# A change to a kernel

A Trainium2 kernel in raw Bass. Each change is traced through the code before it is run; then its result is given, and at the end why.

## The inputs

From the reference program:

~~~python
D_MODEL = 1024
BATCH = 1
SEQ = 1024
DEPTH = 2
DEC_BATCH = 8
DEC_SEQ = 1
PAST_LEN = 4096
PAGE_SIZE = 128
N_MIXERS = 2
N_CONV_LAYERS = (DEPTH + 1) // 2
N_ATTN_LAYERS = DEPTH // 2
CONV_WIDTH = 3
N_HEADS = 8
QK_NOPE_DIM = 128
QK_ROPE_DIM = 64
V_HEAD_DIM = 128
Q_LORA_RANK = 384
KV_LORA_RANK = 256
D_FF = 2816
ROPE_THETA = 10000.0
RMS_EPS = 1e-6
Q_BLOCK = 128
N_MOD = 6
ATTN_SCALE = (QK_NOPE_DIM + QK_ROPE_DIM) ** -0.5
kernel_name = 'hybrid_shortconv_mla_convffn_step'
~~~

The reference program's inputs, by name, type and shape:

~~~text
x_prompt: float32 [1, 1024, 1024]
x_sample: float32 [8, 1, 1024]
cache_kv_latent: float32 [1, 320, 128, 256]
cache_k_rope: float32 [1, 320, 128, 64]
state_mixconv: float32 [1, 8, 2, 1024]
state_ffnconv: float32 [2, 8, 2, 2816]
page_table: int32 [8, 32]
c_prompt: float32 [1, 1024]
c_sample: float32 [8, 1024]
mod_w: float32 [2, 1024, 6144]
mod_b: float32 [2, 6144]
norm_mix_pre: float32 [2, 1024]
norm_mix_post: float32 [2, 1024]
norm_ffn_pre: float32 [2, 1024]
norm_ffn_post: float32 [2, 1024]
sc_w_in: float32 [1, 1024, 3072]
sc_conv_w: float32 [1, 3, 1024]
sc_w_out: float32 [1, 1024, 1024]
mla_w_qa: float32 [1, 1024, 384]
mla_qa_norm: float32 [1, 384]
mla_w_qb: float32 [1, 384, 1536]
mla_w_kva: float32 [1, 1024, 320]
mla_kv_norm: float32 [1, 256]
mla_w_kvb: float32 [1, 256, 2048]
mla_w_o: float32 [1, 1024, 1024]
ffn_w_in: float32 [2, 1024, 5632]
ffn_conv_w: float32 [2, 3, 2816]
ffn_conv_b: float32 [2, 2816]
ffn_w_out: float32 [2, 2816, 1024]
~~~

## The kernel

This version passes the check below. Parts that the changes do not touch are left out, as marked.

~~~python
from contextlib import ExitStack, contextmanager
import numpy as np
import concourse.bass as bass
from concourse import mybir
F32 = mybir.dt.float32
F32R = mybir.dt.float32r
BF16 = mybir.dt.bfloat16
I32 = mybir.dt.int32
ALU = mybir.AluOpType
ACT = mybir.ActivationFunctionType
AX = mybir.AxisListType
P = 128
D = 1024
KD = D // P
TP = 1024
NS = 8
T = TP + NS
# ... lines 18 to 20 left out
UC, NU = T // 3, 3
PL = TP - (NU - 1) * UC
RB = UC // 4
# ... lines 24 to 39 left out
class Block:
    def __init__(self, slot, done, before, kt, loads):
        self.slot, self.done, self.before, self.kt, self.loads = slot, done, before, kt, loads
def block_plan():
    last, loads = [0] * 9, [0] * 9
    blocks, first = [], {}
    def add(stage, slots, kts, dmas=None):
        first[stage] = len(blocks)
        for n, (s, kt) in enumerate(zip(slots, kts)):
            loads[s] += 16 * (dmas[n] if dmas else 1)
            blocks.append(Block(s, len(blocks) + 1, last[s], kt, loads[s]))
            last[s] = len(blocks)
    resident = [5, 6, 7, 8, 0, 1, 2, 3]
    after = [4, 5] + [n % 5 for n in range(2 * KF - 2 + NU * KD * len(PARTS22))]
# ... lines 54 to 62 left out
    return blocks, first
# ... lines 64 to 88 left out
def build(nc, ins, outs):
# ... lines 90 to 107 left out
    WB = KD * P * 4
    A_H = arena(2 * KD * T4)
    A_U = arena(38528)
# ... lines 111 to 117 left out
    h_hi = at("h_hi", [P, KD, T], A_H, F32R)
    h_lo = at("h_lo", [P, KD, T], A_H + KD * T4, F32R)
# ... lines 120 to 123 left out
    w_lo = [at(f"w_lo{i}", [P, KD, P], o, F32R) for i, o in enumerate(slots_at)]
    w_hi = [at(f"w_hi{i}", [P, KD, P], o + WB, F32R) for i, o in enumerate(slots_at)]
# ... lines 126 to 131 left out
    xc = at("xc", [P, KD, UC], A_U)
# ... lines 133 to 265 left out
    assert off <= A_C
    y_tok = [at(f"y_tok{i}{z}", [P, KD, T], A_H + z * KD * T4)[:, :, i * P:(i + 1) * P] for i in range(2) for z in range(2)]
    with ExitStack() as ctx:
        ps = ctx.enter_context(nc.psum_tensor("ps", [P, 8, 512], F32))
        def bank(b):
            return ps[:, b, :]
        def upset(s):
            return ps[:, 3 * s:3 * s + NU, 0:UC]
        rs, stat_b = ps[:, 2, 0:UC], ps[0:RB, 2, UC:UC + 4]
        def chunked(ap):
            return ap.rearrange("p (c n) -> p c n", c=NU)
        def sem(name):
            return ctx.enter_context(nc.semaphore(name))
        const_ready = sem("const_ready")
        vec_in, c_loaded, mix_loaded, ffn_loaded = sem("vec_in"), sem("c_loaded"), sem("mix_loaded"), sem("ffn_loaded")
        x_loaded, xs_loaded, state_out = sem("x_loaded"), sem("xs_loaded"), sem("state_out")
        csil_ready = sem("csil_ready")
        setup_t, setup_e = sem("setup_t"), sem("setup_e")
        xt_t, xt_e = sem("xt_t"), sem("xt_e")
        mod_loaded = [sem("mod_loaded0"), sem("mod_loaded1")]
        mod_mm, mrow_e = sem("mod_mm"), sem("mrow_e")
        mod_t, mod_done = sem("mod_t"), sem("mod_done")
        raw_ready = [sem(f"raw_ready{i}") for i in range(9)]
        hi_ready, w_ready, w_done = sem("hi_ready"), sem("w_ready"), sem("w_done")
        a_e, mul_done, conv_done, act_done = sem("a_e"), sem("mul_done"), sem("conv_done"), sem("act_done")
        g_ready, g_out = sem("g_ready"), [sem("g_out0"), sem("g_out1")]
        gh_ready, gl_ready = sem("gh_ready"), sem("gl_ready")
        tail_ready, tail_t_done, tail_e, tail_out = sem("tail_ready"), sem("tail_t_done"), sem("tail_e"), sem("tail_out")
        act_in, ah_ready, al_ready = [sem(f"act_in{n}") for n in range(3)], sem("ah_ready"), sem("al_ready")
        o_mm, o_e = sem("o_mm"), sem("o_e")
        so_added, sx_ready, sx_added = sem("so_added"), sem("sx_ready"), sem("sx_added")
        stat_ready, var_ready, root_ready = sem("stat_ready"), sem("var_ready"), sem("root_ready")
# ... lines 298 to 303 stand in the diff
        qc_mm, m1_e = sem("qc_mm"), sem("m1_e")
        ssm_ready, statm_ready = sem("ssm_ready"), sem("statm_ready")
        varm_ready, rootm_ready = sem("varm_ready"), sem("rootm_ready")
        lat_r, kpe_r, kh_r, kl_r = sem("lat_r"), sem("kpe_r"), sem("kh_r"), sem("kl_r")
        qn_t, qn_h, qn_r = sem("qn_t"), sem("qn_h"), sem("qn_r")
        wn_h, wn_r, wr_h, wr_r = sem("wn_h"), sem("wn_r"), sem("wr_h"), sem("wr_r")
        nope_mm, nope_e = sem("nope_mm"), sem("nope_e")
        rp_mm, rp_free, rp_add, rp_h, rp_r = sem("rp_mm"), sem("rp_free"), sem("rp_add"), sem("rp_h"), sem("rp_r")
        vk_mm, vk_e, ql_mm, qlat_r = sem("vk_mm"), sem("vk_e"), sem("ql_mm"), sem("qlat_r")
        tok_t, tok_e, tok_out = sem("tok_t"), sem("tok_e"), [sem("tok_out0"), sem("tok_out1")]
        s_mm, nm_ready, e_ready, p_ready = sem("s_mm"), sem("nm_ready"), sem("e_ready"), sem("p_ready")
        p_t_mm, p_t_e, pv_mm, pv_e = sem("p_t_mm"), sem("p_t_e"), sem("pv_mm"), sem("pv_e")
        head_out = [sem("head_out0"), sem("head_out1")]
        ptab_in, rows_ready = sem("ptab_in"), sem("rows_ready")
        pg_in = [sem(f"pg_in{u}") for u in range(6)]
        sn_mm, dec_ready, kt_mm, kt_ea, kt_ed = sem("sn_mm"), sem("dec_ready"), sem("kt_mm"), sem("kt_ea"), sem("kt_ed")
        sc_mm, top_ready, de_ready = sem("sc_mm"), sem("top_ready"), sem("de_ready")
        et_mm, et_e, dpv, op_e = sem("et_mm"), sem("et_e"), sem("dpv"), sem("op_e")
        cmb_pe, cmb_dve, cmb_act = sem("cmb_pe"), sem("cmb_dve"), sem("cmb_act")
        wv_in, ov_mm, ov_e, ov_out = sem("wv_in"), sem("ov_mm"), sem("ov_e"), sem("ov_out")
        yt_mm, yt_ea, yt_ed = sem("yt_mm"), sem("yt_ea"), sem("yt_ed")
        y_out = [sem(f"y_out{i}") for i in range(4)]
        ORD = [7, 0, 6, 1, 5, 2, 4, 3]
        UNITS = H * KT_TOK
        PV_AFTER = {2: 3, 3: 0, 6: 2, 7: 1}
        def q_tile(n):
            return ORD[n % KT_TOK]
        def turn_items(n):
            return sum(q_tile(u) // 4 + 1 for u in range(n))
        def values_before(n):
            return sum(u % KT_TOK in PV_AFTER for u in range(n))
        def score_ps(n):
# ... lines 336 to 341 left out
        def up_cols(c):
            return slice(c * UC, (c + 1) * UC)
# ... lines 344 to 349 left out
        blocks, first = block_plan()
        UP0 = {"sc": 0, "f0": KD, "f1": KD + KF}
        DOWN = ["so", "d0", "op", "d1"]
# ... lines 353 to 368 left out
        def down_block(d, c, m, n):
            b = first[DOWN[d]]
            return blocks[b + m] if d % 2 == 0 else blocks[b + (c * KD + m) * 3 + n]
        def o_ready(d, c, m):
# ... lines 373 to 375 left out
            return w_done, k.done
# ... lines 377 to 382 left out
        def act_at(d, c, k0, k1):
            if d % 2 == 0:
                if c == 0:
                    return act8_hi[:, k0:k1, :], act8_lo[:, k0:k1, :], act8_raw[:, k0:k1, :]
                q, cols = k0, up_cols(c)
            elif c == 0:
                return act_hi[:, k0:k1, :], act_lo[:, k0:k1, :], act_raw[:, k0:k1, :]
            elif c == 1 and k0 < 16:
                q, cols = k0 % 8, up_cols(1 + k0 // 8)
            elif c == 2 and k0 >= 16:
                q, cols = k0 - 16, up_cols(2)
# ... lines 394 to 397 left out
            return h_hi[:, q:q + n, cols], h_lo[:, q:q + n, cols], h_raw[:, q:q + n, cols]
        def y_tiles(c):
            last = (2 * P, UC - 2 * P) if c < NU - 1 else (2 * P, PL - 2 * P)
            return [(0, P), (P, P), last] + ([(PL, NS)] if c == NU - 1 else [])
# ... lines 402 to 407 left out
        def _(sp):
            def load(n, src):
                k = blocks[n]
                wait(sp, w_done, k.before)
                sp.dma_start(w_raw[k.slot][:, 0:k.kt, :], src).then_inc(raw_ready[k.slot], 16)
# ... lines 413 to 456 left out
            for f in range(KD):
                for u, c in enumerate((D, 2 * D, 0)):
                    n = 3 * f + u
                    if n == 4:
                        sp.wait_ge(h_ready, NU)
# ... lines 462 to 469 left out
            k = blocks[n1 + 2]
            wait(sp, w_done, k.before)
            for half in range(2):
                sp.dma_start(w_raw[k.slot][:, :, half * DR:(half + 1) * DR], src[:, :, KR:KR + DR]
                             ).then_inc(raw_ready[k.slot], 16)
            load(n1 + 3, block_cols(w_qa, 0))
            sp.wait_ge(h_ready, 3 * NU)
# ... lines 477 to 504 left out
            sp.dma_start(act_d[NU - 1, :, 0:H, PL:UC], ovs[:]).then_inc(ov_out, 16)
# ... lines 506 to 508 left out
        def _(pool):
# ... lines 510 to 526 left out
            pool.tensor_scalar(rows16[:], rows16[:], 8, None, ALU.mult).then_inc(rows_ready, 1)
# ... lines 528 to 549 left out
            def load_x(d, c):
                pool.dma_start(xc[:], x_d[c]).then_inc(xc_in, 16)
            def store_x(d, c):
                pool.wait_ge(x_new, 24 * d + KD * (c + 1))
                pool.dma_start(x_d[c], xc[:]).then_inc(x_out, 16)
            def down_moves(d):
                if d == 1 or d == 3:
                    k = down_block(d, 0, KD - 1, 0)
                    pool.wait_ge(w_done, k.done)
                    load_act(d, 2)
                    k = down_block(d, 0, KD - 1, 2)
                    pool.wait_ge(w_done, k.done)
# ... lines 562 to 566 left out
                pool.wait_ge(h_ready, NU * (d + 1) + 1)
                load_x(d, 1)
                if d == 1:
                    k = down_block(d, 1, KD - 1, 1)
                    pool.wait_ge(w_done, k.done)
                    load_act(d, 5)
                store_x(d, 1)
                pool.wait_ge(h_ready, NU * (d + 1) + 2)
# ... lines 575 to 577 left out
            for c in range(NU):
                pool.dma_start(x_d[c], xT[:, :, up_cols(c)]).then_inc(x_saved, 16)
# ... lines 580 to 637 left out
            for c in range(NU):
                for t0, n in y_tiles(c):
                    pool.wait_ge(yt_ea, yt + 1)
                    pool.wait_ge(yt_ed, yt + 1)
                    dst = y_sample if t0 == PL and c == NU - 1 else y_prompt[c * UC + t0:c * UC + t0 + n, :]
# ... lines 643 to 646 left out
                    if yt == 3:
                        k = down_block(3, 1, KD - 1, 1)
                        pool.wait_ge(w_done, k.done)
# ... lines 650 to 657 left out
        def _(act):
            split = [0]
            def hi_to(n):
                while split[0] <= min(n, len(blocks) - 1):
                    k = blocks[split[0]]
                    act.wait_ge(raw_ready[k.slot], k.loads)
                    act.activation(w_hi[k.slot][:, 0:k.kt, :], w_raw[k.slot][:, 0:k.kt, :], ACT.Copy
# ... lines 665 to 696 left out
            def h_round(j, m, u, b):
                c = j % NU
                act.wait_ge(u_ready, KD * j + m + 1)
                if m == 0 and c == NU - 1:
                    act.activation(h_hi[:, :, TP:T], u[:, :, PL:UC], ACT.Copy)
                n = UC if c < NU - 1 else PL
                act.activation(h_hi[:, m, c * UC:c * UC + n], u[:, m, 0:n], ACT.Identity, bias=b[:, m, 0:1]
# ... lines 704 to 708 left out
            for c in range(NU):
                for m in range(KD):
                    square_x(c, m, xT[:, :, up_cols(c)], sqs)
# ... lines 712 to 740 left out
            def down8(d):
                b = first[DOWN[d]]
                l = d // 2
                j0 = NU * (d + 1)
                B = mod(l, 3)
# ... lines 746 to 757 left out
                for c in (1, 2):
# ... lines 759 to 762 left out
                    for m in range(KD):
                        square_x(j0 + c - 1, m, xc, sqx)
# ... lines 765 to 771 left out
                    for m in range(KD):
                        h_round(j0 + c - 1, m, xc, B)
# ... lines 774 to 778 left out
                for m in range(KD):
                    square_x(j0 + 2, m, xc, sqx)
                hi_to(b + KD + 3)
                root(q_post(d, 2) + 1)
                for m in range(KD):
                    h_round(j0 + 2, m, xc, B)
# ... lines 785 to 790 left out
            def down22(d):
                b = first[DOWN[d]]
                l = d // 2
                j0 = NU * (d + 1)
                more = d < 3
                B = mod(1, 0)
                act.preload_act_table(ACT.Sqrt)
                yt = 0
                for c in range(NU):
                    for m in range(KD):
# ... lines 801 to 811 left out
                        if m == 1 and c:
                            if more:
                                square_x(j0 + c - 1, 0, xc, sqx)
                            out_tile(d, c, 0)
                            for k in range(1, KD if more else 0):
                                square_x(j0 + c - 1, k, xc, sqx)
                        if m == 2 and c and more:
                            root(q_post(d, c - 1) + 1)
                        if m == 3 and c and more:
                            for k in range(KD):
                                h_round(j0 + c - 1, k, xc, B)
# ... lines 823 to 831 left out
                if more:
                    for m in range(KD):
                        square_x(j0 + 2, m, xc, sqx)
                    hi_to(i0 + 5)
                    root(q_post(d, 2) + 1)
                    for m in range(KD):
                        h_round(j0 + 2, m, xc, B)
# ... lines 839 to 845 left out
            def conv_in(stage, f, n, parity):
                k = blocks[n]
                act.wait_ge(w_done, k.done)
                wait(act, conv_done, UP0[stage] + f)
                act.activation(chunked(a_sb[:, 2:2 + T]), upset(parity), ACT.Copy).then_inc(a_e, 1)
# ... lines 851 to 882 left out
            def m1_done(n):
                act.wait_ge(w_done, blocks[n1 + n].done)
            hi_to(n1 + 3)
            for m in range(KC):
                m1_done(m)
                act.activation(chunked(latn[:, m, :]), upset(m), ACT.Copy)
                act.activation(chunked(sqm[m][:]), upset(m), ACT.Square).then_inc(m1_e, 1)
            hi_to(n1 + 4)
            m1_done(2)
            act.activation(chunked(kpe[:]), upset(0), ACT.Copy).then_inc(m1_e, 1)
# ... lines 893 to 897 left out
            def q_part(c, m):
# ... lines 899 to 904 left out
                elif m == 0:
                    act.wait_ge(ssm_ready, c // 2 + 1)
                act.activation(q_raw[:, m, up_cols(c)], bank(3 * ((c + 1) % 2) + m)[:, 0:UC], ACT.Copy)
                act.activation(sqm[(c + 1) % 2][:, m * UC:(m + 1) * UC], bank(3 * ((c + 1) % 2) + m)[:, 0:UC],
                               ACT.Square).then_inc(m1_e, 1)
            def q_round(c):
                act.wait_ge(qn_t, c + 1)
                act.activation(qn_hi[:, :, up_cols(c)], q_raw[:, :, up_cols(c)], ACT.Copy).then_inc(qn_h, 1)
            def nope_out(n):
                c, h = n // H, n % H
                act.wait_ge(nope_mm, n + 1)
                act.activation(qno[:, h, up_cols(c)], bank(n % 6)[:, 0:UC], ACT.Copy, scale=SCALE).then_inc(nope_e, 1)
# ... lines 917 to 1027 left out
        def _(dve):
# ... lines 1029 to 1035 left out
            def lo_to(n):
                while split[0] <= min(n, len(blocks) - 1):
                    k = blocks[split[0]]
                    dve.wait_ge(hi_ready, k.done)
                    dve.tensor_tensor(w_lo[k.slot][:, 0:k.kt, :], w_raw[k.slot][:, 0:k.kt, :],
                                      w_hi[k.slot][:, 0:k.kt, :].bitcast(F32), ALU.subtract
# ... lines 1042 to 1051 left out
            def taps(b, kt, w, dst):
                state = bank(b)[:, 0:kt * 2 * NS].rearrange("p (m b k) -> p m b k", m=kt, b=NS)
                for k, out in ((0, dst), (1, ptmp[:, 0:kt, :])):
                    step(dve.tensor_tensor(out, state[:, :, :, k],
                                           w[:, k * kt:(k + 1) * kt].unsqueeze(2).to_broadcast([P, kt, NS]), ALU.mult))
# ... lines 1057 to 1077 left out
                return modv[:, (l * MODS + kind) * KD:(l * MODS + kind + 1) * KD, :]
            def gain(n, l):
                return v_norm[:, (2 * n + l) * KD:(2 * n + l + 1) * KD].unsqueeze(2).to_broadcast([P, KD, MLANES])
            for l in range(2):
                for s in range(2):
                    step(dve.scalar_tensor_tensor(mod(l, 3 * s + 1), mod(l, 3 * s + 1), 1.0, gain(2 * s, l),
                                                  ALU.add, ALU.mult))
                    step(dve.tensor_tensor(mod(l, 3 * s + 2), mod(l, 3 * s + 2), gain(2 * s + 1, l), ALU.mult))
            settle()
            def newton(k, sem_):
                dst, v, w = t_inv[:, 0:k], t_var[:, 0:k], t_root[:, 0:k]
                step(dve.reciprocal(dst, w))
                settle()
                step(dve.tensor_tensor(w, dst, v, ALU.mult))
                settle()
                step(dve.scalar_tensor_tensor(w, w, -0.5, dst, ALU.mult, ALU.mult))
                settle()
                dve.scalar_tensor_tensor(dst, w, 1.5, dst, ALU.add, ALU.mult).then_inc(sem_, 1)
            def inv_root(q):
                dve.wait_ge(stat_ready, q)
                dve.tensor_scalar(t_var[:, 0:4], stat_b, 1.0 / D, EPS, ALU.mult, ALU.add).then_inc(var_ready, 1)
                dve.wait_ge(root_ready, q)
                newton(4, inv_ready)
            def rs_in(q):
                dve.wait_ge(rs_ready, q)
            def add_squares(n, m, dst, tiles, sem_):
                wait(dve, sem_, n + m - 1)
                dve.tensor_tensor(dst[:], (tiles[0] if m == 1 else dst)[:], tiles[m % 2][:], ALU.add).then_inc(sem_, 1)
            def add_x(j, m, tiles):
                dve.wait_ge(sx_ready, KD * j + m + 1)
                add_squares(7 * j, m, ss_x, tiles, sx_added)
            def add_o(d, c, m):
# ... lines 1110 to 1116 stand in the diff
                settle()
                step(dve.tensor_tensor(u[:, :, PL:UC], tmp_s[:], B[:, :, 1:MLANES], ALU.add))
                settle()
            def modulate(j, x, u, A, B):
                c = j % NU
                n = UC
                if c == NU - 1:
                    n = PL
                    modulate_s(j, x, u, A, B)
# ... lines 1126 to 1132 stand in the diff
                    dve.wait_ge(hh_ready, KD * j + m + 1)
                    if c == NU - 1 and m == 0:
                        dve.tensor_tensor(h_lo[:, :, TP:T], u[:, :, PL:UC], h_hi[:, :, TP:T].bitcast(F32), ALU.subtract)
                    cols = slice(c * UC, c * UC + n)
                    ins = dve.scalar_tensor_tensor(h_lo[:, m, cols], u[:, m, 0:n], B[:, m, 0:1],
# ... lines 1138 to 1143 stand in the diff
                    settle()
                    step(dve.tensor_tensor(tmp_s[:], tmp_s[:], rs[:, PL:UC].unsqueeze(1).to_broadcast([P, KD, NS]),
                                           ALU.mult))
                    settle()
                    dve.wait_ge(xc_in, 16 * (NU * d + c + 1))
                    step(dve.tensor_tensor(xc[:, :, PL:UC], xc[:, :, PL:UC], tmp_s[:], ALU.add))
            def scale_tiles(d, c, G, ms):
                n = UC if c < NU - 1 else PL
                t = 24 * d + KD * c
                for m in ms:
                    dve.scalar_tensor_tensor(o_sb[:, m, 0:n], o_sb[:, m, 0:n], G[:, m, 0:1], rs[:, 0:n],
                                             ALU.mult, ALU.mult).then_inc(t_done, 1)
                dve.wait_ge(xc_in, 16 * (NU * d + c + 1))
                for m in ms:
                    dve.wait_ge(t_done, t + m + 1)
                    dve.tensor_tensor(xc[:, m, 0:n], xc[:, m, 0:n], o_sb[:, m, 0:n], ALU.add).then_inc(x_new, 1)
            dve.wait_ge(xt_e, 2 * (KT_TOK + 1))
            for c in range(NU):
                for m in range(1, KD):
                    add_x(c, m, sqs)
                inv_root(c + 1)
                rs_in(c + 1)
                modulate(c, xT[:, :, up_cols(c)], u8, mod(0, 1), mod(0, 0))
                if c == 0:
                    lo_to(1)
                h_low(c, u8, mod(0, 0), range(KD))
            def act_lo_group(d, i):
                c, k0, k1 = groups_of(d)[i]
                hi, lo, raw = act_at(d, c, k0, k1)
                dve.wait_ge(ah_ready, AL0[DOWN[d]] + i + 1)
                dve.tensor_tensor(lo, raw, hi.bitcast(F32), ALU.subtract).then_inc(al_ready, 1)
            def q_post(d, c):
# ... lines 1176 to 1178 left out
            def down8(d, kt, t0):
                b, l, j0 = first[DOWN[d]], d // 2, NU * (d + 1)
                G, A, B = mod(l, 2), mod(l, 4), mod(l, 3)
# ... lines 1182 to 1193 left out
                        add_o(d, 0, m - 1)
                for c in (1, 2):
                    add_o(d, c - 1, KD - 1)
                    inv_root(q_post(d, c - 1))
                    rs_in(q_post(d, c - 1))
                    scale_tiles(d, c - 1, G, range(4))
                    if c == 2:
                        lo_to(b + KD + 1)
                    scale_tiles(d, c - 1, G, range(4, KD))
                    for m in range(1, KD):
                        add_x(j0 + c - 1, m, sqx)
                    for m in range(1, 4):
                        add_o(d, c, m)
                    inv_root(q_post(d, c - 1) + 1)
                    rs_in(q_post(d, c - 1) + 1)
                    x_stored(d, c - 1)
                    modulate(j0 + c - 1, xc, xc, A, B)
                    for m in (4, 5):
                        add_o(d, c, m)
                    h_low(j0 + c - 1, xc, B, range(KD))
                    add_o(d, c, 6)
                    if c == 2:
                        lo_to(b + KD + 2)
                add_o(d, 2, KD - 1)
                inv_root(q_post(d, 2))
                rs_in(q_post(d, 2))
                scale_o(d, 2, G)
                scale_tiles(d, 2, G, range(4))
                scale_tiles(d, 2, G, range(4, KD))
                for m in range(1, KD):
                    add_x(j0 + 2, m, sqx)
                lo_to(b + KD + 3)
# ... lines 1226 to 1233 stand in the diff
                    dve.wait_ge(y_out[yt % 4], 16 * (yt // 4))
                dve.tensor_copy(y_tok[yt % 4][0:n, 4:KD, :], bank((1, 4)[yt % 2])[0:n, :].rearrange("p (k n) -> p k n", k=4)
                                ).then_inc(yt_ed, 1)
            def down22(d, t0):
                b, j0 = first[DOWN[d]], NU * (d + 1)
                l = d // 2
                more = d < 3
                G, A, B = mod(l, 5), mod(1, 1), mod(1, 0)
                yt = 0
                for c in range(NU):
                    for m in range(KD):
                        i0 = b + (c * KD + m) * 3
                        if m == 0 and c:
                            add_o(d, c - 1, KD - 1)
                        if m >= 2:
                            add_o(d, c, m - 1)
                        lo_to(i0 + 3)
                        if m == 0 and c:
                            act_lo_group(d, 3 * c - 1)
                            inv_root(q_post(d, c - 1))
                        lo_to(i0 + 4)
                        if m == 1 and c:
                            rs_in(q_post(d, c - 1))
                            scale_tiles(d, c - 1, G, range(4))
                            scale_tiles(d, c - 1, G, range(4, KD))
                            for k in range(1, KD if more else 0):
                                add_x(j0 + c - 1, k, sqx)
                        if m == 2 and c and more:
                            inv_root(q_post(d, c - 1) + 1)
                            x_stored(d, c - 1)
                        if m == 3 and c and more:
                            rs_in(q_post(d, c - 1) + 1)
                            modulate(j0 + c - 1, xc, xc, A, B)
                        if m == 4 and c and more:
                            h_low(j0 + c - 1, xc, B, range(KD))
                        if m in (5, 6) and c < 2:
                            act_lo_group(d, 3 * c + m - 5)
                        if m in (3, 4, 5) and c and not more:
                            y_out_tile(yt, y_tiles(c - 1)[m - 3][1])
                            yt += 1
                        if c < 2 or m < KD - 1:
                            lo_to(i0 + 5)
                        if m == 0 and not c:
                            tails_out(KF, t0)
                add_o(d, 2, KD - 1)
                inv_root(q_post(d, 2))
                rs_in(q_post(d, 2))
                scale_o(d, 2, G)
                scale_tiles(d, 2, G, range(4))
                scale_tiles(d, 2, G, range(4, KD))
                if more:
                    for m in range(1, KD):
                        add_x(j0 + 2, m, sqx)
                    lo_to(i0 + 5)
# ... lines 1288 to 1295 stand in the diff
                        yt += 1
            def conv(stage, j, taps_w, kt, prev):
                w = [taps_w[:, j + k * kt:j + k * kt + 1] for k in range(3)]
                step(dve.tensor_copy(tail[:, j, :], a_sb[:, 2 + TP - 2:2 + T]))
                step(dve.tensor_scalar(y_sb[:, 0:TP], a_sb[:, 0:TP], w[0], None, ALU.mult))
                step(dve.tensor_copy(y_sb[:, TP:T], prev[:, j, :]))
                settle()
                step(dve.scalar_tensor_tensor(y_sb[:, 0:TP], a_sb[:, 1:1 + TP], w[1], y_sb[:, 0:TP],
                                              ALU.mult, ALU.add))
                settle()
                dve.scalar_tensor_tensor(y_sb[:], a_sb[:, 2:2 + T], w[2], y_sb[:], ALU.mult, ALU.add
                                         ).then_inc(conv_done, 1)
            def tails_out(kt, t0):
                if kt == KF:
                    dve.wait_ge(g_out[0], 8 * (UP0["f0" if t0 == 2 else "f1"] + KF))
                for g in range(-(-kt // 4)):
                    n = min(4, kt - 4 * g)
                    dve.wait_ge(tail_t_done, t0 + g + 1)
                    dve.tensor_copy(tail_t[:, g * 4 * P:(g * 4 + n) * P], bank([0, 1, 3, 4][g % 4])[0:TAIL, 0:n * P]
                                    ).then_inc(tail_e, 1)
            def gate(stage, f, n, parity):
                k = blocks[n]
                dve.wait_ge(w_done, k.done)
                wait(dve, g_out[f % 2], 8 * UP0[stage] + 16 * (f // 2))
                dve.tensor_tensor(chunked(g_sb[f % 2][:]), chunked(y_sb[:]), upset(parity), ALU.mult).then_inc(g_ready, 1)
            def gate_low(stage, f, hi, lo):
                dve.wait_ge(gh_ready, UP0[stage] + f + 1)
                dve.tensor_tensor(lo[:, f, :], g_sb[f % 2][:, 0:UC], hi[:, f, :].bitcast(F32), ALU.subtract
                                  ).then_inc(gl_ready, 1)
            def conv_start(h):
                dve.wait_ge(h_ready, h)
                step(dve.memset(a_sb[:, 0:2], 0.0))
# ... lines 1328 to 1331 left out
            for f in range(KD):
# ... lines 1333 to 1339 left out
                k = blocks[b + 1]
                dve.wait_ge(w_done, k.done)
                dve.tensor_tensor(chunked(a_sb[:, 2:2 + T]), chunked(a_sb[:, 2:2 + T]), upset(1 - f % 2), ALU.mult
# ... lines 1343 to 1375 left out
            def rsqrt_m(n, src, dim):
                k = src.shape[1]
                dve.wait_ge(statm_ready, n)
                dve.tensor_scalar(t_var[:, 0:k], src, 1.0 / dim, EPS, ALU.mult, ALU.add).then_inc(varm_ready, 1)
# ... lines 1380 to 1388 left out
            for k in range(KC):
                ins = dve.scalar_tensor_tensor(chunked(latn[:, k, :]), chunked(latn[:, k, :]), v_kvn[:, k:k + 1],
                                               ps[:, 5:8, 0:UC], ALU.mult, ALU.mult)
# ... lines 1392 to 1397 left out
            def q_norm(c):
                cols, s2 = up_cols(c), sqm[(c + 1) % 2]
# ... lines 1400 to 1403 left out
                for k in range(KQ):
                    ins = dve.scalar_tensor_tensor(q_raw[:, k, cols], q_raw[:, k, cols], v_qan[:, k:k + 1],
                                                   bank(6 + c % 2)[:, 0:UC], ALU.mult, ALU.mult)
# ... lines 1407 to 1420 left out
            step(dve.tensor_tensor(rope_c[:], kpe[:], tabC[:], ALU.mult))
            for g in range(4):
                o = 32 * (g ^ 1)
                step(dve.tensor_tensor(rope_s[o:o + 32, :], kpe[32 * g:32 * g + 32, :], tabS[32 * g:32 * g + 32, :],
                                       ALU.mult))
# ... lines 1426 to 1432 left out
            for i in range(H // 2):
                dve.wait_ge(rp_mm, i + 1)
                step(dve.scalar_tensor_tensor(chunked(rope_c[:]), upset(0), SCALE, chunked(tabC[:]),
                                              ALU.mult, ALU.mult))
                for g in range(4):
                    o = 32 * (g ^ 1)
                    step(dve.scalar_tensor_tensor(chunked(rope_s[o:o + 32, :]), upset(0)[32 * g:32 * g + 32],
                                                  SCALE, chunked(tabS[32 * g:32 * g + 32, :]), ALU.mult, ALU.mult))
# ... lines 1441 to 1473 left out
            def norm(n):
# ... lines 1475 to 1478 left out
                dve.tensor_scalar(p_sb(n)[:, 0:nk], p_sb(n)[:, 0:nk], st[:, 2, n % 4:n % 4 + 1], None, ALU.mult
# ... lines 1480 to 1496 left out
            step(dve.tensor_tensor(sq_now[:], bank(6)[0:NS, 0:NS * H].rearrange("p (b h) -> p b h", h=H),
                                   eye.unsqueeze(2).to_broadcast([NS, NS, H]), ALU.mult))
# ... lines 1499 to 1532 left out
            step(dve.tensor_tensor(wden[:, 0:4, :], wgt[:, 0:4, :], cm[:, 1, :, 0:H], ALU.mult))
# ... lines 1534 to 1539 left out
            step(dve.tensor_tensor(w_pad[:, :, 0:H], wgt[:, 0:4, :], low.unsqueeze(1).to_broadcast([NS, 4, H]), ALU.mult))
            step(dve.tensor_tensor(wden[:, 0, :], wgt[:, 4, :], low, ALU.mult))
            settle()
            dve.sem_inc(cmb_dve, 1)
            step(dve.tensor_tensor(e_diag[:], eye.unsqueeze(2).to_broadcast([NS, NS, H]),
                                   wden[:, 0, :].unsqueeze(1).to_broadcast([NS, NS, H]), ALU.mult))
            dve.wait_ge(cmb_pe, 2)
            step(dve.tensor_tensor(comb[:], sel[:].unsqueeze(1).to_broadcast([P, NS, H]),
                                   bank(2)[:, 0:NS].unsqueeze(2).to_broadcast([P, NS, H]), ALU.mult))
# ... lines 1549 to 1557 left out
        def _(pe):
# ... lines 1559 to 1609 left out
                ins.then_inc(mod_t, 1)
            mod_product(0)
            mod_product(1)
            mod_turn(0)
            mod_product(0)
            mod_turn(1)
            mod_product(1)
            mod_turn(0)
            with loop(pe, 2 * MODS - 2, {mods[0]: 16, mods[1]: 16, evacs: 2, turns: 2}):
                mod_product(0)
                mod_turn(1)
                mod_product(1)
                mod_turn(0)
            mod_turn(1)
            def token_sums(out, src):
                for t in range(src.shape[1] // RB):
                    ins = pe.matmul(out[:, t:t + 1], src[:, t * RB:(t + 1) * RB], ones[:, 0:1], start=True, stop=True,
                                    skip_group_check=True)
                return ins
            def spread(out, k0):
                for t in range(4):
                    ins = pe.matmul(out[:, t * RB:(t + 1) * RB], t_inv[:, k0 + t:k0 + t + 1].to_broadcast([RB, P]),
                                    ident[0:RB, 0:RB], start=True, stop=True, skip_group_check=True)
                return ins
            def stat_x(q, j):
                pe.wait_ge(sx_added, 7 * (j + 1))
                wait(pe, var_ready, q - 1)
                token_sums(stat_b, ss_x).then_inc(stat_ready, 1)
            def stat_o(q, d, c):
                pe.wait_ge(so_added, 7 * (NU * d + c + 1))
                wait(pe, var_ready, q - 1)
                token_sums(stat_b, ss_o).then_inc(stat_ready, 1)
# ... lines 1642 to 1648 stand in the diff
                    pe.wait_ge(u_ready, KD * (NU * (d + 1) + c))
                else:
                    pe.wait_ge(t_done, 24 * d + KD * c)
                spread(rs, 0).then_inc(rs_ready, 1)
            def q_post(d, c):
                return NU + 6 * d + (2 * c if d < 3 else c) + 1
            for c in range(NU):
                stat_x(c + 1, c)
                pe.wait_ge(inv_ready, c + 1)
                wait(pe, u_ready, KD * c)
                spread(rs, 0).then_inc(rs_ready, 1)
            def product(n, o, c, between=None):
                k = blocks[n]
                for t in range(KD):
                    pe.matmul(o, w_hi[k.slot][:, t, :], h_hi[:, t, up_cols(c)], start=t == 0, stop=False)
                    pe.matmul(o, w_hi[k.slot][:, t, :], h_lo[:, t, up_cols(c)], start=False, stop=False)
                    ins = pe.matmul(o, w_lo[k.slot][:, t, :], h_hi[:, t, up_cols(c)], start=False, stop=t == KD - 1)
                    if between and t in between:
                        between[t]()
                return ins
            def up_part(n, s, cs, between=None):
                k = blocks[n]
                pe.wait_ge(w_ready, k.done)
                for c in cs:
                    ins = product(n, upset(s)[:, c, :], c, between)
                    if c == NU - 1:
                        ins.then_inc(w_done, 1)
            def out_tile(d, c, m, between):
                parts = parts_of(d)
                prev = o_before(d, c, m)
                if prev is not None:
                    pe.wait_ge(o_e, 24 * d + prev + 1)
                o = bank(o_tile(d, c, m))[:, 0:UC]
                for n, (k0, k1) in enumerate(parts):
# ... lines 1683 to 1692 left out
                    for t in range(k1 - k0):
                        pe.matmul(o, w_hi[k.slot][:, t, :], hi[:, t, :], start=k0 + t == 0, stop=False)
                        pe.matmul(o, w_hi[k.slot][:, t, :], lo[:, t, :], start=False, stop=False)
                        ins = pe.matmul(o, w_lo[k.slot][:, t, :], hi[:, t, :], start=False, stop=k0 + t == parts[-1][1] - 1)
                        if k0 + t in between:
                            between[k0 + t]()
                    if d % 2 or c == NU - 1:
                        ins.then_inc(w_done, 1)
# ... lines 1701 to 1710 left out
            def y_turn(yt, t0, n):
                for half in range(2):
                    wait(pe, (yt_ea, yt_ed)[half], yt - 1)
                    for k in range(4):
                        ins = trans(bank(((0, 3), (1, 4))[half][yt % 2])[0:n, k * P:(k + 1) * P],
                                    xc[:, 4 * half + k, t0:t0 + n])
                    ins.then_inc(yt_mm, 1)
            def down(d, kt, nt, t0):
                yt = 0
                for c in range(NU):
                    for m in range(KD):
                        if m == 0 and c == 1 and kt:
                            pe.wait_ge(tail_e, t0 - (-kt // 4))
                        q, j = q_post(d, c - 1), NU * (d + 1) + c - 1
                        between = {}
                        if c and d % 2 == 0:
                            between = {0: {5: lambda: stat_o(q, d, c - 1)}, 1: {0: lambda: spread_o(q, d, c - 1)},
                                       4: {4: lambda: stat_x(q + 1, j)}, 5: {0: lambda: spread_x(q + 1, d, c - 1)}}.get(m, {})
                        elif c and m == 0:
                            between = {15: lambda: stat_o(q, d, c - 1), 20: lambda: spread_o(q, d, c - 1)}
                        elif c and d < 3 and m == 2:
                            between = {15: lambda: stat_x(q + 1, j), 20: lambda: spread_x(q + 1, d, c - 1)}
                        out_tile(d, c, m, between)
                        if c == 0 and m == 0 and kt:
                            tails(kt, nt, t0)
                        if d == 3 and c and m in (2, 3, 4):
                            if m == 2:
                                pe.wait_ge(x_new, 24 * d + KD * c)
                            y_turn(yt, *y_tiles(c - 1)[m - 2])
                            yt += 1
                if d == 3:
                    stat_o(q_post(d, 2), d, 2)
                    spread_o(q_post(d, 2), d, 2)
                    pe.wait_ge(x_new, 24 * d + KD * NU)
                    for t, n in y_tiles(2):
                        y_turn(yt, t, n)
                        yt += 1
            def ahead(d, a, v):
                h = NU * (d + 1)
                pe.wait_ge(h_ready, h + 2)
                wait(pe, o_e, 24 * d + 16 + 4)
                q = q_post(d, 2)
                up_part(a, 0, [0], {3: lambda: stat_o(q, d, 2), 7: lambda: spread_o(q, d, 2)})
                up_part(a, 0, [1])
# ... lines 1755 to 1763 stand in the diff
                up_part(b, 0, [c])
                up_part(b + 1, 1, [c])
            pe.wait_ge(a_e, 1)
            up_part(b + 2, 0, range(NU))
            for f in range(1, KD):
                p, n = f % 2, b + 3 * f
                pe.wait_ge(mul_done, f)
                up_part(n, p, range(NU))
                pe.wait_ge(g_ready, f)
                up_part(n + 1, 1 - p, range(NU))
                pe.wait_ge(a_e, f + 1)
                up_part(n + 2, p, range(NU))
            down(0, KD, 1, 0)
            def ffn(l):
                b, u0 = first[f"f{l}"], UP0[f"f{l}"]
                ahead(2 * l, b, b + 1)
                for f in range(1, KF):
                    pe.wait_ge(a_e, u0 + f)
                    up_part(b + 2 * f, 0, range(NU))
                    pe.wait_ge(g_ready, u0 + f)
                    up_part(b + 2 * f + 1, 1, range(NU))
                down(2 * l + 1, KF, 2 + l, 2 + 6 * l)
            ffn(0)
            n1 = first["m1"]
            ahead(1, n1, n1 + 1)
            pe.wait_ge(m1_e, 1)
            up_part(n1 + 2, 0, range(NU))
            def spread_m(n):
                pe.wait_ge(invm_ready, n)
                if n == 1:
                    for c in range(NU):
                        ins = spread(bank(5 + c)[:, 0:UC], 4 * c)
                else:
                    pe.wait_ge(lat_r, 1)
                    wait(pe, qn_t, n - 3)
                    ins = spread(bank(6 + n % 2)[:, 0:UC], 0)
# ... lines 1800 to 1802 left out
            def q_stat(c):
                pe.wait_ge(ssm_ready, c + 2)
                pe.wait_ge(varm_ready, c + 1)
                token_sums(bank(6 + c % 2)[0:RB, UC:UC + 4], rsm[:, up_cols(c)]).then_inc(statm_ready, 1)
            def q_product(c, m):
                k = blocks[n1 + 3 + m]
# ... lines 1809 to 1812 left out
                elif c == 1:
# ... lines 1814 to 1820 left out
                else:
                    ins.then_inc(w_done, 1)
# ... lines 1823 to 1830 left out
            def nope(n):
# ... lines 1832 to 1839 left out
                for k in range(KQ):
                    o = bank(n % 6)[:, 0:UC]
                    pe.matmul(o, wn_hi[:, k, h, :], qn_hi[:, k, up_cols(c)], start=k == 0, stop=False)
                    pe.matmul(o, wn_hi[:, k, h, :], qn_lo[:, k, up_cols(c)], start=False, stop=False)
                    ins = pe.matmul(o, wq_lo[:, k, h, 0:DN], qn_hi[:, k, up_cols(c)], start=False, stop=k == KQ - 1)
# ... lines 1845 to 1851 left out
            def rope_pair(i):
# ... lines 1853 to 1857 left out
                for c in range(NU):
                    for k in range(KQ):
                        o = upset(0)[:, c, :]
                        pe.matmul(o, wr_hi[:, k, i, :], qn_hi[:, k, up_cols(c)], start=k == 0, stop=False)
                        pe.matmul(o, wr_hi[:, k, i, :], qn_lo[:, k, up_cols(c)], start=False, stop=False)
                        ins = pe.matmul(o, wr_lo[:, k, i, :], qn_hi[:, k, up_cols(c)], start=False, stop=k == KQ - 1)
# ... lines 1864 to 2070 left out
def kernel(**inputs):
# ... lines 2072 to 2074 left out
    arrays, ins, outs = {}, [], []
    for name in _INS:
# ... lines 2077 to 2079 left out
        elif name == "x_sample":
# ... lines 2081 to 2090 left out
~~~

## The check

Each version is built for the chip and then run in the instruction-level simulator with its race detector on. The run must end, and the outputs must be finite and agree with the reference within bounds. A version can fail by a data race, a semaphore race, a deadlock, NaN or inf, wrong values, a read of memory that it has not written, or a refusal by the build. The simulator fills memory that was never written with NaN and refuses most reads of bytes that still belong to an earlier tile.

## Change 1, to the kernel above

~~~diff
--- before.py
+++ after.py
@@ -298,6 +298,7 @@
         inv_ready, rs_ready, invm_ready, rsm_ready = sem("inv_ready"), sem("rs_ready"), sem("invm_ready"), sem("rsm_ready")
         xc_in, t_done, x_new, x_out = sem("xc_in"), sem("t_done"), sem("x_new"), sem("x_out")
         u_ready, hh_ready, h_ready = sem("u_ready"), sem("hh_ready"), sem("h_ready")
+        hk_ready = sem("hk_ready")
         dve_step = sem("dve_step")
         x_saved = sem("x_saved")
         tab_in, wq_in, kvv_in, kvk_in = sem("tab_in"), sem("wq_in"), sem("kvv_in"), sem("kvk_in")
@@ -1110,7 +1111,7 @@
                 if m:
                     dve.wait_ge(o_e, 24 * d + KD * c + m + 1)
                     add_squares(7 * (NU * d + c), m, ss_o, sq, so_added)
-            def modulate_s(j, x, u, A, B):
+            def modulate_s(j, x, u, A, B, rs=rs):
                 step(dve.tensor_tensor(tmp_s[:], x[:, :, -NS:], A[:, :, 1:MLANES], ALU.mult))
                 settle()
                 step(dve.tensor_tensor(tmp_s[:], tmp_s[:], rs[:, PL:UC].unsqueeze(1).to_broadcast([P, KD, NS]), ALU.mult))
@@ -1126,7 +1127,7 @@
                 for m in range(KD):
                     dve.scalar_tensor_tensor(u[:, m, 0:n], x[:, m, 0:n], A[:, m, 0:1], rs[:, 0:n], ALU.mult, ALU.mult
                                              ).then_inc(u_ready, 1)
-            def h_low(j, u, B, ms):
+            def h_low(j, u, B, ms, tile_sem=None):
                 c = j % NU
                 n = UC if c < NU - 1 else PL
                 for m in ms:
@@ -1138,6 +1139,18 @@
                                                    h_hi[:, m, cols].bitcast(F32), ALU.add, ALU.subtract)
                     if m == KD - 1:
                         ins.then_inc(h_ready, 1)
+                    elif tile_sem is not None:
+                        ins.then_inc(tile_sem, 1)
+            def last_h(d, A, B):
+                j = NU * (d + 2) - 1
+                rs = bank(7)[:, 0:UC]
+                modulate_s(j, xc, xc, A, B, rs)
+                for m in range(KD + 1):
+                    if m < KD:
+                        dve.scalar_tensor_tensor(xc[:, m, 0:PL], xc[:, m, 0:PL], A[:, m, 0:1], rs[:, 0:PL], ALU.mult, ALU.mult
+                                                 ).then_inc(u_ready, 1)
+                    if m:
+                        h_low(j, xc, B, [m - 1], hk_ready)
             def scale_o(d, c, G):
                 if c == NU - 1:
                     step(dve.tensor_tensor(tmp_s[:], o_sb[:, :, PL:UC], G[:, :, 1:MLANES], ALU.mult))
@@ -1226,8 +1239,7 @@
                 inv_root(q_post(d, 2) + 1)
                 rs_in(q_post(d, 2) + 1)
                 x_stored(d, 2)
-                modulate(j0 + 2, xc, xc, A, B)
-                h_low(j0 + 2, xc, B, range(KD))
+                last_h(d, A, B)
             def y_out_tile(yt, n):
                 dve.wait_ge(yt_mm, 2 * yt + 2)
                 if yt >= 4:
@@ -1288,8 +1300,7 @@
                     inv_root(q_post(d, 2) + 1)
                     rs_in(q_post(d, 2) + 1)
                     x_stored(d, 2)
-                    modulate(j0 + 2, xc, xc, A, B)
-                    h_low(j0 + 2, xc, B, range(KD))
+                    last_h(d, A, B)
                 else:
                     for _, n in y_tiles(2):
                         y_out_tile(yt, n)
@@ -1642,7 +1653,7 @@
             def spread_x(q, d, c):
                 pe.wait_ge(inv_ready, q)
                 pe.wait_ge(t_done, 24 * d + KD * (c + 1))
-                spread(rs, 0).then_inc(rs_ready, 1)
+                spread(rs if c < NU - 1 else bank(7)[:, 0:UC], 0).then_inc(rs_ready, 1)
             def spread_o(q, d, c):
                 pe.wait_ge(inv_ready, q)
                 if d < 3 or c == 0:
@@ -1755,9 +1766,19 @@
                 up_part(v, 1, [0])
                 up_part(v, 1, [1], {3: lambda: stat_x(q + 1, h + 2)})
                 spread_x(q + 1, d, 2)
-                pe.wait_ge(h_ready, h + 3)
-                up_part(a, 0, [2])
-                up_part(v, 1, [2])
+                c = NU - 1
+                for t in range(KD):
+                    if t < KD - 1:
+                        pe.wait_ge(hk_ready, (KD - 1) * d + t + 1)
+                    else:
+                        pe.wait_ge(h_ready, h + 3)
+                    for n, s in ((a, 0), (v, 1)):
+                        k, o = blocks[n], upset(s)[:, c, :]
+                        pe.matmul(o, w_hi[k.slot][:, t, :], h_hi[:, t, up_cols(c)], start=t == 0, stop=False)
+                        pe.matmul(o, w_hi[k.slot][:, t, :], h_lo[:, t, up_cols(c)], start=False, stop=False)
+                        ins = pe.matmul(o, w_lo[k.slot][:, t, :], h_hi[:, t, up_cols(c)], start=False, stop=t == KD - 1)
+                        if t == KD - 1:
+                            ins.then_inc(w_done, 1)
             b = first["sc"]
             for c in range(NU):
                 pe.wait_ge(h_ready, c + 1)
~~~

### Trace

1. The hunks in order.
- H1: new semaphore `hk_ready`.
- H2: `modulate_s` takes `rs` as a parameter, default `ps[:, 2, 0:UC]` (bank 2).
- H3: `h_low` gains `tile_sem`; tiles m < 7 increment it, tile 7 still increments `h_ready`.
- H4: new `last_h(d, A, B)`: reads `rs = bank(7)[:, 0:UC]`, interleaves the scaling of `xc` (`u_ready`) with `h_low` one tile behind (`hh_ready`, `hk_ready`, `h_ready`).
- H5, H6: `down8` and `down22` call `last_h` in place of `modulate` and `h_low` for chunk 2.
- H7: `spread_x` writes bank 7 when c = 2.
- H8: `ahead` replaces two `up_part(..., [2])` calls by a loop over t that feeds `upset(0)[:, 2, :]` and `upset(1)[:, 2, :]`, waiting on `hk_ready` or `h_ready`, and increments `w_done`.

2. Numbers. T = 1032, UC = 344, PL = 1024 − 688 = 336, NS = 8, RB = 86. `upset(0)` is banks 0 to 2, `upset(1)` banks 3 to 5. So H8 writes bank 2 (block a) and bank 5 (block v), columns 0:344. Bank 2 is also the old `rs`, with `stat_b` at columns 344:348. `last_h` runs for d = 0, 2 (`down8`) and d = 1 (`down22`, `more`); `ahead` runs with d = 0, 1, 2 in that order. `j = NU*(d+2) − 1` gives 5, 8, 11, equal to `j0 + 2` = 3(d+1)+2.

3. Counts of `hk_ready`. Each `last_h` calls `h_low` with m−1 = 0..7; seven calls increment `hk_ready`, the eighth `h_ready`. Totals are 7, 14, 21 after d = 0, 1, 2. PE waits `7*d + t + 1`: d = 0 gives 1..7, d = 1 gives 8..14, d = 2 gives 15..21. At t = 7 it waits `h_ready >= h + 3` = 6, 9, 12, the same value as before. Only DVE increments it, one per instruction. `u_ready` still gets 8 per call, and `w_done` gets one for a, then one for v, as the removed `up_part` calls gave at c = 2. All counts agree.

4. Can the interleave deadlock? For d = 0, j = 5: DVE scales tile 0 (`u_ready` 41), scales tile 1 (42), then waits `hh_ready >= KD*j + 0 + 1` = 41. ACT's `h_round(5, 0)` waits `u_ready >= 41`, already issued. Last trip m = 8: no scaling, wait `hh_ready >= 48`, needing `u_ready >= 48` from trip m = 7. Before its rounds ACT runs `hi_to(b + KD + 3)` and `root`, neither moved. PE waits only on DVE increments that follow `rs_in`, which `spread_x` supplies just ahead of the loop. No cycle forms.

5. Are PE's reads of `h_hi` and `h_lo` ordered? At t, PE reads `[:, t, 688:1032]`. Columns 688:1024 of `h_lo` tile t are written by the instruction carrying the increment, after `dve.wait_ge(hh_ready, KD*j + m + 1)`, which covers `h_hi` tile t. Columns 1024:1032 of all tiles are written once: by ACT at m = 0 ahead of the round's second activation, and by DVE's `tensor_tensor(h_lo[:, :, TP:T], ...)` directly ahead of the tile 0 instruction. The increment line of `h_round` is left out. The Trainium skill (PSUM — Partial Sum Buffer) states that the ScalarE and VectorE queues are strict FIFO and that an engine-attached increment fires on completion; the sample write sits ahead of the instruction that takes `hk_ready` to 7d+1, which PE passes at t = 0. Tiles t+1.. still being written are disjoint from tile t.

6. Why bank 7, and does bank 2 now collide? PE starts writing bank 2 at t = 0 while DVE still scales tiles 2..7. With `rs` in bank 2 that would be overwritten; both H4 reads (`modulate_s(..., rs)` and `rs[:, 0:PL]`) use bank 7, and H7 writes it for c = 2, reached only from `ahead`, since `down` calls `spread_x` with c−1 ∈ {0, 1}. Remaining bank 2 users: `scale_tiles` reads the old `rs`, closed by `pe.wait_ge(t_done, 24*d + KD*(c+1))` in `spread_x` (24, 48, 72), with `scale_o` ahead of it on DVE. The read of `stat_b` in `inv_root(q+1)` precedes `inv_ready`, closed by `pe.wait_ge(inv_ready, q)`. DVE's `h_low` touches SBUF only, so bank 2 is PE's alone.

7. Bank 5. It held an out tile of chunk 2 at most. PE passed `so_added >= 7*(3d+3)` in `stat_o(q, d, 2)`, whose last add waits `o_e >= 24d + 16 + 7 + 1` = 24d + 24. Every out tile of the stage is evacuated before the loop.

8. Accumulation flags. Two groups are now open together, a in bank 2 and v in bank 5. The same page says a first matmul clears written-bits only in the bank holding its output, so the groups do not disturb each other. Each has `start=t == 0` on its first matmul and `stop` at t = 7. No `token_sums` or `spread` runs inside the loop, so nothing else starts in bank 2 while it is open.

9. Is bank 7 free when `spread_x` writes it? By step 7 all out tiles are evacuated, whichever banks `o_tile` uses; its body is left out. Tail transposes are read from banks 0, 1, 3, 4. The write covers four blocks of 86 columns on 128 partitions, 0:344, all that DVE reads, and `rs_in(q_post(d, 2) + 1)` orders the read after `rs_ready`. Earlier users at d = 2 (attention) lie before a whole `down` stage; their bank arguments are left out.

10. Who writes bank 7 next, and is DVE done? DVE's last read is the scaling of tile 7, issued before the `h_low` of tiles 6 and 7. PE passes `h_ready >= h + 3` at t = 7, so every later PE write follows it. That covers `spread(bank(5 + c)...)` in `spread_m(1)` after d = 1, and the next `spread_x` into bank 7. During the DVE reads PE writes only banks 2 and 5. ACT's next PSUM reads (`conv_in`, `m1_done`) wait on `w_done`, which rises at t = 7.

11. Removed waits. The two `up_part` calls carried `pe.wait_ge(w_ready, k.done)`; `up_part(a, 0, [0], ...)` and `up_part(v, 1, [0])` already passed them. Slot release: `w_done` for a fires on a's last matmul, after which only v's weights are read. The tensor engine page (TensorE: Matmul & The Clock Gate) states that matmuls complete in program order, so the increment covers all of a.

12. DVE neighbours and legality. The scaling takes one PSUM tensor input, an SBUF tensor and a pointer scalar, which is legal. `h_low` for tile m−1 reads `xc[:, m−1]`, written by DVE earlier; the chain `u_ready` → ACT → `hh_ready` orders it. `xc[:, :, PL:UC]` from `modulate_s` ends in `settle()`. `x_stored(d, 2)` still precedes the in-place writes. The last DVE use of `xc` still carries `h_ready`, so later waiters on it see the same state.

13. Weighing. No printed line shows an unordered pair, a miscount or a cycle. The riskiest new access is PE's read of `h_lo[:, t, 1024:1032]` after only `hk_ready`, closed by `pe.wait_ge(hk_ready, (KD - 1) * d + t + 1)` at t = 0 with the sample write ahead on the DVE queue; next comes bank 7, closed by `rs_in` and the `h_ready` wait. The forecast is a pass.

Verdict before the run: it passes the check (chance of passing: 82 in 100).

### Result

The version passed the check. It also gave the right result on a Trainium2 chip.

## Why change 1 passed

A near version failed with a data race:

~~~text
PsumBankConflict: PSUM bank conflict (core 0): PE WRITE(ps) and the earlier DVE READ(ps) both use PSUM bank 2, partitions 0-31, and nothing orders them: the earlier instruction is DVE instruction #405 and engine PE is only synchronized with DVE instructions through #402.
[cut]
~~~

From that version to this one:

~~~diff
--- before.py
+++ after.py
@@ -1112,5 +1112,5 @@
                     dve.wait_ge(o_e, 24 * d + KD * c + m + 1)
                     add_squares(7 * (NU * d + c), m, ss_o, sq, so_added)
-            def modulate_s(j, x, u, A, B):
+            def modulate_s(j, x, u, A, B, rs=rs):
                 step(dve.tensor_tensor(tmp_s[:], x[:, :, -NS:], A[:, :, 1:MLANES], ALU.mult))
                 settle()
@@ -1144,5 +1144,6 @@
             def last_h(d, A, B):
                 j = NU * (d + 2) - 1
-                modulate_s(j, xc, xc, A, B)
+                rs = bank(7)[:, 0:UC]
+                modulate_s(j, xc, xc, A, B, rs)
                 for m in range(KD + 1):
                     if m < KD:
@@ -1653,5 +1654,5 @@
                 pe.wait_ge(inv_ready, q)
                 pe.wait_ge(t_done, 24 * d + KD * (c + 1))
-                spread(rs, 0).then_inc(rs_ready, 1)
+                spread(rs if c < NU - 1 else bank(7)[:, 0:UC], 0).then_inc(rs_ready, 1)
             def spread_o(q, d, c):
                 pe.wait_ge(inv_ready, q)
~~~

The change lets TensorE start the chunk 2 products while VectorE is still scaling `xc`. Block a accumulates into `upset(0)[:, 2, :]`, which is bank 2, the home of the old `rs`. TensorE begins at t = 0 after `hk_ready` reaches 7d + 1, a wait that covers only the scalings of tiles 0 and 1 in `last_h`; tiles 2 to 7 still read `rs[:, 0:PL]`.

In the near version those reads went to bank 2. The message names a PE write and an earlier DVE read of bank 2 with nothing ordering them; the only DVE reads that the diff moves off bank 2 are those of `last_h`, and those ahead of the first `hk_ready` increment are ordered, so the read is one of these later scalings. The rule is the message's, and the Trainium skill (PSUM — Partial Sum Buffer) agrees: two engines on one bank and quadrant at once raise a collision error and can return wrong data. Before the change, `pe.wait_ge(h_ready, h + 3)` stood ahead of every chunk 2 matmul and covered all those reads.

The passing version moves the factor away: `spread(rs if c < NU - 1 else bank(7)[:, 0:UC], 0)` writes bank 7, and `rs = bank(7)[:, 0:UC]` makes `last_h` read it. The remaining bank 2 reads are closed by the `inv_ready` and `t_done` waits in `spread_x`; later writes of bank 7 follow the `h_ready` wait at t = 7.

The trace in hindsight. Step 6 decided it: PE writes bank 2 at t = 0 while DVE still scales tiles 2 to 7, so the factor had to leave bank 2; the near version's conflict on bank 2 confirms that risk. Steps 5, 7, 9 and 10 rested partly on left-out lines: the increment of `h_round`, `o_tile`, the `o_e` increments, the earlier users of bank 7 and ACT's work during the loop. The pass settles, for the simulated run, that bank 7 was free at `spread_x` and that the sample columns 1024:1032 were ordered by the first `hk_ready` wait.

To carry over. When one wait for a whole stage is replaced by per-tile waits so that matmuls start early, list every PSUM bank the early matmuls write and check that no other engine still reads that bank after the first of the finer increments.
